# A change to a kernel

A Trainium2 kernel in Tile. Each change is traced through the code before it is run; then its result is given, and at the end why.

## The inputs

From the reference program:

~~~python
D_MODEL = 1024
BATCH = 1
SEQ = 256
DEPTH = 2
D_CONV = D_MODEL // 2
D_POOL = D_MODEL // 2
CONV_K = 31
POOL_WINDOWS = (2, 4, 8, 16)
N_POOL_GROUPS = len(POOL_WINDOWS)
POOL_GROUP = D_POOL // N_POOL_GROUPS
POOL_OUT_GROUP = D_MODEL // N_POOL_GROUPS
N_BRANCHES = 2
D_IN = 2 * D_CONV + D_POOL + N_BRANCHES * D_MODEL
N_EXPERT_GROUPS = 4
EXPERTS_PER_GROUP = 8
N_EXPERTS = N_EXPERT_GROUPS * EXPERTS_PER_GROUP
TOP_K = 2
D_EXPERT = D_MODEL // 4
N_MOD = 6
EPS = 1e-6
kernel_name = "hybrid_conformer_pool_hmoe_adaln"
_drawn_inputs = setup_inputs
def setup_inputs(seed: int = 0) -> dict:
    key = jax.random.key(seed)
    ks = jax.random.split(key, 24)
    f32 = jnp.float32
    nrm = lambda k, shape, scale: (jax.random.normal(k, shape, f32) * scale)
    return {
        "x": nrm(ks[0], (BATCH, SEQ, D_MODEL), 1.0),
        "c": nrm(ks[1], (BATCH, D_MODEL), 1.0),
        "mixer_norm_g": 1.0 + nrm(ks[2], (DEPTH, D_MODEL), 0.05),
        "w_ada": nrm(ks[3], (DEPTH, D_MODEL, N_MOD * D_MODEL), 0.5 * D_MODEL ** -0.5),
        "b_ada": nrm(ks[4], (DEPTH, N_MOD * D_MODEL), 0.02),
        "w_in": nrm(ks[5], (DEPTH, D_MODEL, D_IN), D_MODEL ** -0.5),
        "conv_w": nrm(ks[6], (DEPTH, CONV_K, D_CONV), CONV_K ** -0.5),
        "conv_b": nrm(ks[7], (DEPTH, D_CONV), 0.02),
        "conv_ln_g": 1.0 + nrm(ks[8], (DEPTH, D_CONV), 0.05),
        "conv_ln_b": nrm(ks[9], (DEPTH, D_CONV), 0.02),
        "w_conv_out": nrm(ks[10], (DEPTH, D_CONV, D_MODEL), D_CONV ** -0.5),
        "b_conv_out": nrm(ks[11], (DEPTH, D_MODEL), 0.02),
        "pool_w": nrm(ks[12], (DEPTH, N_POOL_GROUPS, POOL_GROUP, POOL_OUT_GROUP), POOL_GROUP ** -0.5),
        "pool_scale": 1.0 + nrm(ks[13], (DEPTH, D_MODEL), 0.1),
        "w_out": nrm(ks[14], (DEPTH, D_MODEL, D_MODEL), D_MODEL ** -0.5),
        "ffn_norm_g": 1.0 + nrm(ks[15], (DEPTH, D_MODEL), 0.05),
        "w_router_group": nrm(ks[16], (DEPTH, D_MODEL, N_EXPERT_GROUPS), D_MODEL ** -0.5),
        "b_router_group": nrm(ks[17], (DEPTH, N_EXPERT_GROUPS), 0.01),
        "w_router_expert": nrm(ks[18], (DEPTH, D_MODEL, N_EXPERTS), D_MODEL ** -0.5),
        "b_router_expert": nrm(ks[19], (DEPTH, N_EXPERTS), 0.01),
        "w_expert_gate": nrm(ks[20], (DEPTH, N_EXPERTS, D_MODEL, D_EXPERT), D_MODEL ** -0.5),
        "w_expert_up": nrm(ks[21], (DEPTH, N_EXPERTS, D_MODEL, D_EXPERT), D_MODEL ** -0.5),
        "w_expert_down": nrm(ks[22], (DEPTH, N_EXPERTS, D_EXPERT, D_MODEL), D_EXPERT ** -0.5),
        "final_norm_g": 1.0 + nrm(ks[23], (D_MODEL,), 0.05),
    }
def setup_inputs(seed=0):
    import zlib
    import numpy as np
    out = dict(_drawn_inputs(seed))
    spreads = {}
    factors = {'mixer_norm_g': 2.668,
     'conv_b': 5.169,
     'conv_ln_g': 3.905,
     'conv_ln_b': 7.336,
     'b_conv_out': 6.111,
     'b_router_group': 25.222,
     'b_router_expert': 19.291}
    for name, (base, spread) in spreads.items():
        noise = np.random.default_rng([zlib.crc32(name.encode()), seed]).standard_normal(out[name].shape)
        drawn = base * np.exp(spread * noise) if base else spread * noise
        out[name] = __import__('jax').numpy.asarray(drawn.astype(out[name].dtype))
    for name, factor in factors.items():
        out[name] = (out[name] * factor).astype(out[name].dtype)
    return out
~~~

## The kernel

This version passes the check below. Parts that the changes do not touch are left out, as marked.

~~~python
from contextlib import ExitStack
import concourse.bass as bass
import concourse.tile as tile
from concourse import mybir
from concourse._compat import with_exitstack
F32 = mybir.dt.float32
F32R = mybir.dt.float32r
BF = mybir.dt.bfloat16
I32 = mybir.dt.int32
U32 = mybir.dt.uint32
AF = mybir.ActivationFunctionType
OP = mybir.AluOpType
AX = mybir.AxisListType
E = mybir.EngineType
PSUM = bass.MemoryType.PSUM
P = 128
D = 1024
KC = D // P
SEQ = 256
TT = SEQ // P
DEPTH = 2
DCONV = 512
CONV_K = 31
WINDOWS = (2, 4, 8, 16)
NG = 4
EPG = 8
NE = NG * EPG
DE = 256
EPS = 1e-6
CAP = 64
SPC = 256
NCHUNK = NE * CAP // SPC
RING = 13
NSLOT = RING + 2
RC = 8 + NE
BIG = 3.0e38
LEAD = 2
START = {0: ((0, 0), 0, 1, 4, 2, 5, 3, 6, 7, (0, 1), (1, 0), (1, 1)),
         1: ((0, 0), (0, 1), 0, 1, 4, 2, 5, 3, 6, 7, (1, 0), (1, 1))}
DIV_DVE = {0, 1, 2, 3}
FILL = (8, 4, 8)
TAPS1, TAPS2 = 7, 6
ON_DVE = {2, 4, 6, 8, 30, 32, 34, 35, 36, 38}
@with_exitstack
def trunk(ctx, tc, x, c, mixer_norm_g, w_ada, b_ada, w_in, conv_w, conv_b, conv_ln_g, conv_ln_b,
# ... lines 46 to 49 left out
    cst = ctx.enter_context(tc.tile_pool(name="cst", bufs=1))
    ring = ctx.enter_context(tc.tile_pool(name="ring", bufs=RING))
    work = ctx.enter_context(tc.tile_pool(name="work", bufs=1))
    two = ctx.enter_context(tc.tile_pool(name="two", bufs=2))
    psA = ctx.enter_context(tc.tile_pool(name="psA", bufs=2, space=PSUM))
    psB = ctx.enter_context(tc.tile_pool(name="psB", bufs=2, space=PSUM))
    psT = ctx.enter_context(tc.tile_pool(name="psT", bufs=1, space=PSUM))
    psD = ctx.enter_context(tc.tile_pool(name="psD", bufs=3, space=PSUM))
    def pa(shape):
        return psA.tile(shape, F32, name="pa", tag="pa")
    def pb(shape):
        return psB.tile(shape, F32, name="pb", tag="pb")
    def pt(shape):
        return psT.tile(shape, F32, name="pt", tag="pt")
    def pd(shape):
        return psD.tile(shape, F32, name="pd", tag="pd")
# ... lines 66 to 68 left out
    tiles = {}
# ... lines 70 to 72 left out
    def plan(key, src, shape, slot=None):
        order[key] = len(stream)
        ordinal.append((ordinal[-1] if ordinal else 0) + (slot is None))
        stream.append((key, src, shape, slot))
    def trickle():
        if small:
            dst, src = small.pop(0)
            nc.sync.dma_start(out=dst, in_=src)
    def fits(i):
        key, _, _, slot = stream[i]
        if slot is None:
            return ordinal[i] - (ordinal[state["done"]] if state["done"] >= 0 else 0) <= RING
        return extra.get(slot, -1) <= state["done"] and state["mixers"] >= key[1]
    def issue():
        while state["issued"] < len(stream) and fits(state["issued"]):
            key, src, (a, b), slot = stream[state["issued"]]
            if slot is None:
                t = ring.tile([P, 2048], F32, name="wt", tag="wt")
            else:
                t = work.tile([P, 2048], F32, name="wx", tag=slot)
# ... lines 93 to 103 left out
    def need(*keys):
        return [tiles[k] for k in keys]
    finished = set()
    def done(key):
        finished.add(key)
        while state["done"] + 1 < len(stream) and stream[state["done"] + 1][0] in finished:
            state["done"] += 1
        issue()
    def plan_ada(l, m, part=range(4)):
        v = w_ada[l].rearrange("(p k) n -> p k n", k=KC)
        for i in part:
            plan(("ada", l, m, i), v[:, 2 * i:2 * i + 2, m * D:(m + 1) * D], (2, D))
    def plan_in(l, g):
        v = w_in[l].rearrange("(p k) n -> p k n", k=KC)
        for i in range(2):
            if g < 2:
                c = g * 512 + i * 256
                yield ("in", l, g, i), v[:, :, c:c + 256], (KC, 256)
            else:
                yield ("in", l, g, i), v[:, 4 * i:4 * i + 4, g * 512:(g + 1) * 512], (4, 512)
    def plan_out(l):
        for nm, w, n in (("co", w_conv_out, 2), ("wo", w_out, 4)):
            v = w[l].rearrange("(j p) n -> p j n", p=P)
            for i in range(n):
                plan((nm, l, i), v[:, 2 * i:2 * i + 2, :], (2, D))
    def plan_pair(l, e):
        ents = []
        for h in range(2):
            for j in range(2):
                ents.append((("gu", l, e + j, h),
                             tuple(w[l, e + j].rearrange("(p k) h -> p k h", k=KC)[:, 4 * h:4 * h + 4, :]
                                   for w in (w_expert_gate, w_expert_up)), (KC, DE)))
        wd = w_expert_down[l, e:e + 2].rearrange("e (j p) n -> p e j n", p=P)
        for j in range(2):
# ... lines 138 to 171 left out
    cT = cst.tile([P, KC], F32, name="cT")
    nc.scalar.dma_start(out=cT, in_=c[0].rearrange("(p k) -> p k", k=KC))
    xs = cst.tile([P, TT, D], F32, name="xs")
    for tt in range(TT):
        nc.scalar.dma_start(out=xs[:, tt, :], in_=x[0, tt * P:(tt + 1) * P, :])
    idc = cst.tile([P, P + 4], F32, name="idc")
    ident = idc[:, 2:P + 2]
    ones = cst.tile([P, P], F32, name="ones")
    tri = cst.tile([P, P], BF, name="tri")
    onesb = cst.tile([P, P], BF, name="onesb")
    Q = cst.tile([P, 2, P], F32, name="Q")
    jmp = work.tile([P, P], I32, name="jmp", tag="xn")
# ... lines 184 to 191 left out
    io32c = cst.tile([P, NE], F32, name="io32c")
    iog = cst.tile([P, NG, EPG], F32, name="iog")
    eb = cst.tile([P, NE], BF, name="eb")
    io32 = cst.tile([P, NE], F32, name="io32")
    io256 = cst.tile([P, SPC], F32, name="io256")
    ioch = cst.tile([P, NCHUNK], F32, name="ioch")
# ... lines 198 to 203 left out
    mhalf = cst.tile([P, 2], F32, name="mhalf")
    nc.vector.memset(mhalf, -0.5)
    deps = cst.tile([P, 1], F32, name="deps")
    nc.vector.memset(deps, EPS)
    rc16 = cst.tile([P, 4, 16], F32, name="rc16")
    io16 = cst.tile([P, 16], F32, name="io16")
# ... lines 210 to 214 left out
    cact = cst.tile([P, KC], F32, name="cact")
    cb = cst.tile([P, KC, 32], F32, name="cb")
    nc.scalar.activation(cact, cT, AF.Silu)
    nc.vector.tensor_copy(cb, cact[:, :, None].to_broadcast([P, KC, 32]))
    L = [{} for _ in range(DEPTH)]
    def small_ada(l):
        s = L[l]
        s["bcol"] = cst.tile([P, 6, KC], F32, name=f"bcol{l}")
        small.append((s["bcol"], b_ada[l].rearrange("(m p k) -> p m k", p=P, k=KC)))
        for nm, v in (("mg", mixer_norm_g), ("fg", ffn_norm_g)):
            s[nm] = cst.tile([P, KC], F32, name=f"{nm}{l}")
            small.append((s[nm], v[l].rearrange("(p k) -> p k", k=KC)))
        for nm in ("A1", "B1", "A2", "B2"):
            s[nm] = cst.tile([P, KC], F32, name=f"{nm}{l}")
    def small_mix(l):
        s = L[l]
        rt = work.tile([P, 2 * P + D], F32, name="rows", tag="hT")
# ... lines 232 to 242 left out
        s["wr"] = wr = work.tile([P, KC, RC], F32, name="wr")
# ... lines 244 to 246 left out
        s["br"] = work.tile([P, RC], F32, name="br")
        nc.gpsimd.memset(s["br"], -BIG)
        small.append((s["br"][:, :NG], b_router_group[l:l + 1, :].to_broadcast([P, NG])))
        small.append((s["br"][:, EPG:], b_router_expert[l:l + 1, :].to_broadcast([P, NE])))
        s["rows"] = rows
    def vec_cols(l):
        s = L[l]
        p = pt([P, 2, P])
        for i in range(2):
            nc.tensor.transpose(p[:, i, :], s["rows"][:, i, :], ident)
        col = work.tile([P, 152], F32, name="cols")
        nc.vector.tensor_copy(col[:, :124], p[:, 0, :124])
        nc.vector.tensor_copy(col[:, 124:], p[:, 1, :28])
        s["cw"] = col[:, :124].rearrange("p (k j) -> p k j", j=4)
        s["cb"], s["lg"], s["lb"] = (col[:, i:i + 4] for i in (124, 128, 132))
        s["bo"], s["ps"] = (col[:, i:i + 8] for i in (136, 144))
    def halves(v, h):
        return v.rearrange("p (m k) -> p m k", k=KC)[:, :, 4 * h:4 * h + 4]
    pending = []
    def flush(keep=None):
        held = []
        while pending:
            m, f = pending.pop(0)
            if m == keep:
                held.append((m, f))
            else:
                f()
        pending.extend(held)
    def ada_gen(l, m):
        s = L[l]
        row = m in (2, 5)
        ps = pd([P, 512])
        for i in range(4):
            w, = need(("ada", l, m, i))
            for a in range(2):
                for h in range(2):
                    j = 64 * h + 32 * a
                    nc.tensor.matmul(ps[j:j + 32, :], cb[:, 2 * i + a, :], halves(w[:, a, :], h),
                                     start=i == 0, stop=i == 3)
                    yield
            done(("ada", l, m, i))
        part = two.tile([P, 512], F32, name="part", bufs=3)
        nc.scalar.copy(part, ps)
        if row:
            pv = part.rearrange("p (m k) -> p m k", k=4)
            for h in range(2):
                r = slice(64 * h, 64 * h + 1)
                nc.gpsimd.tensor_tensor(pv[r], pv[r], halves(s["brow"][r], h), op=OP.add)
        def fin():
            if row:
                s["g1" if m == 2 else "g2"] = g = work.tile([P, D], F32, name="gb")
                for h in range(2):
                    p = pd([P, 512])
                    nc.tensor.matmul(p, Q[:, h, :], part, start=True, stop=True)
                    nc.scalar.copy(halves(g, h), p)
                return
            p = (pt if m in (0, 3) else pd)([P, 4, P])
            pk = part.rearrange("p (m k) -> p k m", k=4)
            for k in range(4):
                nc.tensor.transpose(p[:, k, :], pk[:, k, :], ident)
            nm = {0: "B1", 1: "A1", 3: "B2", 4: "A2"}[m]
            nc.vector.tensor_reduce(out=s[nm].rearrange("p (h k) -> p k h", h=2),
                                    in_=p[:, :, ::32].rearrange("p k (h a) -> p k h a", h=2), axis=AX.X, op=OP.add)
            nc.vector.tensor_tensor(s[nm], s[nm], s["bcol"][:, m, :], op=OP.add)
            if nm[0] == "A":
                nc.vector.scalar_tensor_tensor(s[nm], s[nm], 1.0, s["mg" if nm == "A1" else "fg"],
                                               op0=OP.add, op1=OP.mult)
        pending.append((m, fin))
    def square(tt, h, dst, ss):
        hs = slice(h * 512, (h + 1) * 512)
        nc.scalar.activation(dst[:, hs], xs[:, tt, hs], AF.Square, scale=float(D) ** -0.5, accum_out=ss[:, h:h + 1])
    def rms_scale(tt, ss):
        sm = two.tile([P, 1], F32, name="sm")
        nc.vector.scalar_tensor_tensor(sm, ss[:, 0:1], ss[:, 1:2], deps, op0=OP.add, op1=OP.add)
        rs = two.tile([P, 1], F32, name="rs", bufs=4)
        nc.gpsimd.tensor_tensor(rs, sm, mhalf[:, :1], op=OP.pow)
        return rs
    def transposes(tt, xn, hT, A, B):
        v = xn[:, tt, :].rearrange("p (m k) -> p k m", k=KC)
        for h in range(2):
            p = (pa if h == 0 else pb)([P, 4, P])
            for kk in range(4):
                nc.tensor.transpose(p[:, kk, :], v[:, 4 * h + kk, :], ident)
            for kk in range(4):
                k = 4 * h + kk
                dst = hT[:, k, tt * P:(tt + 1) * P]
                if kk % 2:
                    nc.scalar.activation(dst, p[:, kk, :], AF.Identity, bias=B[:, k:k + 1], scale=A[:, k:k + 1])
                else:
                    nc.vector.tensor_scalar(dst, p[:, kk, :], A[:, k:k + 1], B[:, k:k + 1],
                                            op0=OP.mult, op1=OP.add)
    def mm3(o, ah, al, bh, bl, start, stop):
        nc.tensor.matmul(o, ah, bh, start=start, stop=False, skip_group_check=True)
        nc.tensor.matmul(o, ah, bl, start=False, stop=False, skip_group_check=True)
        nc.tensor.matmul(o, al, bh, start=False, stop=stop, skip_group_check=True)
    def mixer(l, mix, norm, g1):
        s = L[l]
        xn, rss = norm
        hT = work.tile([P, 2, KC, SEQ], F32R, name="hhl", tag="big")
        for tt in range(TT):
            nc.vector.tensor_scalar(xn[:, tt, :], xs[:, tt, :], rss[tt], None, op0=OP.mult)
        hps = []
        def transpose_x():
            hps.extend((pa, pb)[kp % 2]([P, 2, SEQ]) for kp in range(4))
            for tt in range(TT):
                v = xn[:, tt, :].rearrange("p (m k) -> p k m", k=KC)
                for k in range(KC):
                    nc.tensor.transpose(hps[k // 2][:, k % 2, tt * P:(tt + 1) * P], v[:, k, :], ident)
        def modulate(kp):
            if kp % 2 == 0:
                st["ft"] = (mix, work)[kp // 2].tile([P, 4, SEQ], F32, name="hf", tag=("acc", "t1")[kp // 2])
            f = st["f", kp] = st["ft"][:, 2 * (kp % 2):2 * (kp % 2) + 2, :]
            for kk in range(2):
                k = 2 * kp + kk
                if kp == 1:
                    nc.scalar.activation(f[:, kk, :], hps[kp][:, kk, :], AF.Identity, bias=s["B1"][:, k:k + 1],
                                         scale=s["A1"][:, k:k + 1])
                else:
                    nc.vector.tensor_scalar(f[:, kk, :], hps[kp][:, kk, :], s["A1"][:, k:k + 1], s["B1"][:, k:k + 1],
                                            op0=OP.mult, op1=OP.add)
        def divide(kp):
            f = st["f", kp]
            ks = slice(2 * kp, 2 * kp + 2)
            nc.scalar.copy(hT[:, 0, ks, :], f)
            eng = nc.vector if kp in DIV_DVE else nc.gpsimd
            eng.tensor_tensor(hT[:, 1, ks, :], f, hT[:, 0, ks, :].bitcast(F32), op=OP.subtract)
        vpad = work.tile([P, 4, 30 + SEQ], F32, name="vpad")
        upad = work.tile([P, 4, 16 + SEQ], F32, name="upad", tag="gb")
        nc.gpsimd.memset(vpad[:, :, :30], 0.0)
        nc.gpsimd.memset(upad[:, :, :16], 0.0)
        st = {}
        seq = in_seq[l] + [("co", l, i) for i in range(2)] + [("wo", l, i) for i in range(4)]
        bufs = [tuple(work.tile([P, 2, 1024], F32R, name=nm, tag=tag) for nm, tag in pair)
                for pair in ((("whi0", "wh"), ("wlo0", "wl0")), (("whi1", "xn"), ("wlo1", "wl1")))]
        sp = {}
        def do_split(n, hf):
            if n >= len(seq):
                return
            w = tiles[seq[n]]
            b = w.shape[2] // 2
            if n == 19 and hf == 0:
                bufs.append(tuple(work.tile([P, 2, 1024], F32R, name=nm, tag=tag)
                                  for nm, tag in (("whi2", "X0"), ("wlo2", "hT"))))
            pair = bufs[n % 2 if n < 19 else 2]
            hi, lo = sp[n, hf] = [t[:, hf, :].rearrange("p (a b) -> p a b", b=b) for t in pair]
            wv = w[:, :, hf * b:(hf + 1) * b]
            nc.scalar.copy(hi, wv)
            eng = nc.vector if 2 * n + hf in ON_DVE else nc.gpsimd
            eng.tensor_tensor(lo, wv, hi.bitcast(F32), op=OP.subtract)
            if hf:
                done(seq[n])
        def mms(n, hf, between=None):
            hi, lo = sp.pop((n, hf))
            if n < 4:
                if hf == 0:
                    st["ps"] = [(pa, pb)[n % 2]([P, 2, SEQ])]
                cols, ks = 1, range(KC)
            else:
                if n % 2 == 0 and hf == 0:
                    st["ps"] = [(pa, pb)[bp]([P, 2, SEQ]) for bp in range(2)]
                cols, ks = 2, range(4 * (n % 2), 4 * (n % 2) + 4)
            for c in range(cols):
                o = st["ps"][0][:, hf, :] if n < 4 else st["ps"][hf][:, c, :]
                bank = hf if n < 4 else c
                for k in ks:
                    kk = k - ks[0]
                    cs = slice(c * P, (c + 1) * P)
                    mm3(o, hi[:, kk, cs], lo[:, kk, cs], hT[:, 0, k, :], hT[:, 1, k, :],
                        k == 0 and bank == 0, k == KC - 1)
                if between and c == 0:
                    between()
        def evac(n):
            if n < 4:
                js = slice(n & 2, (n & 2) + 2)
                if n % 2 == 0:
                    nc.scalar.activation(sg[:, js, :], st["ps"][0], AF.Sigmoid)
                else:
                    nc.vector.tensor_tensor(vpad[:, js, 30:], st["ps"][0], sg[:, js, :], op=OP.mult)
            elif n % 2:
                g = groups[n // 2]
                for bp in range(2):
                    p = st["ps"][bp]
                    if g == 2:
                        nc.scalar.copy(upad[:, 2 * bp:2 * bp + 2, 16:], p)
# ... lines 431 to 435 left out
        def conv(q):
            c = 0 if q < 4 else min(TAPS1 * (q - 4), 26) if q < 8 else 26 + TAPS2 * (q - 8)
            d = 0 if q < 4 else min(TAPS1 * (q - 3), 26) if q < 8 else 26 + TAPS2 * (q - 7)
            for t, j in taps[c:26 if q == 7 else d]:
                src = vpad[:, j, t:t + SEQ]
                w = s["cw"][:, t, j:j + 1]
                if t == 0:
                    nc.vector.tensor_scalar(acc[:, j, :], src, w, s["cb"][:, j:j + 1], op0=OP.mult, op1=OP.add)
                else:
                    nc.vector.scalar_tensor_tensor(acc[:, j, :], src, w, acc[:, j, :], op0=OP.mult, op1=OP.add)
        n16 = 16 + SEQ
        def pw_of(i):
            return st["pw"][:, 3:7] if i % 2 else st["pw"][:, 0:4]
        def pool_sum(i):
            if i == 0:
                st["pw"] = work.tile([P, 7, n16], F32, name="pw", tag="hT")
            prev = pw_of(i - 1) if i else upad
            d = 1 << i
            lo = (1, 3, 7, 16)[i]
            nc.gpsimd.tensor_tensor(pw_of(i)[:, i:, lo:], prev[:, i:, lo:], prev[:, i:, lo - d:n16 - d], op=OP.add)
        def pool_mean(i):
            if i == 0:
                st["pooled"] = work.tile([P, 4, SEQ], F32, name="pooled", tag="t1")
            cur = pw_of(i)
            nc.vector.scalar_tensor_tensor(st["pooled"][:, i, 16:], cur[:, i, 32:], 1.0 / WINDOWS[i], upad[:, i, 32:],
                                           op0=OP.mult, op1=OP.subtract)
            f = two.tile([P, 16], F32, name="f16")
            nc.vector.tensor_tensor(f, cur[:, i, 16:32], rc16[:, i, :], op=OP.mult)
            nc.vector.tensor_tensor(st["pooled"][:, i, :16], f, upad[:, i, 16:32], op=OP.subtract)
        def pool_out(m2):
            pw = tiles["pw", l]
            p = pd([P, 2, SEQ])
            for q in range(2):
                nc.tensor.matmul(p[:, q, :], pw[:, m2, q * P:(q + 1) * P], st["pooled"][:, m2, :],
                                 start=True, stop=True)
            for q in range(2):
                m = 2 * m2 + q
                nc.vector.scalar_tensor_tensor(st["mixed"][:, m, :], p[:, q, :], s["ps"][:, m:m + 1],
                                               st["mixed"][:, m, :], op0=OP.mult, op1=OP.mult)
        def total(src):
            t = two.tile([P, 2, SEQ], F32, name="lt", tag="part", bufs=3)
            nc.vector.tensor_tensor(t, src[:, :2, :], src[:, 2:, :], op=OP.add)
            nc.vector.tensor_tensor(t[:, 0, :], t[:, 0, :], t[:, 1, :], op=OP.add)
            return t[:, 0, :]
        def ln_a():
            t = total(acc)
            pm = pd([P, SEQ])
            nc.tensor.matmul(pm, ones, t, start=True, stop=True)
            nc.vector.scalar_tensor_tensor(acc, pm[:, None, :].to_broadcast([P, 4, SEQ]), -1.0 / DCONV, acc,
                                           op0=OP.mult, op1=OP.add)
            sq = work.tile([P, 4, SEQ], F32, name="sq", tag="vpad")
            nc.scalar.activation(sq, acc, AF.Square)
            st["sq"] = total(sq)
        def ln_b():
# ... lines 490 to 493 left out
            ve = two.tile([P, TT], F32, name="ve")
            nc.vector.tensor_scalar(ve, pv, 1.0 / DCONV, EPS, op0=OP.mult, op1=OP.add)
            rs = two.tile([P, TT], F32, name="rs2")
            nc.gpsimd.tensor_tensor(rs, ve, mhalf, op=OP.pow)
            rb = work.tile([P, TT, P], F32, name="rb", tag="vpad")
# ... lines 499 to 501 left out
        def ln_c():
# ... lines 503 to 506 left out
            ah = work.tile([P, 4, SEQ], F32R, name="ah", tag="vpad")
            al = work.tile([P, 4, SEQ], F32R, name="al", tag="t1")
# ... lines 509 to 515 left out
        with tc.manual_schedule(engines={E.PE, E.DVE, E.Activation, E.Pool}):
# ... lines 517 to 524 left out
            sg = work.tile([P, 4, SEQ], F32, name="sg", tag="t1")
            acc = mix.tile([P, 4, SEQ], F32, name="acc")
            for n in range(14):
                if n == 6:
                    st["mixed"] = work.tile([P, 8, SEQ], F32, name="mixed", tag="X0")
                if n == 10:
                    st["ga"] = work.tile([P, 8, SEQ], F32, name="ga", tag="hT")
                for hf in range(2):
                    mms(n, hf, ln_b if (n, hf) == (13, 1) else None)
                    if n == 0 and hf == 1:
                        vec_cols(l)
                    if n == 11:
# ... lines 537 to 544 left out
                    conv(2 * n + hf)
                    if hf == 0 and 7 <= n <= 10:
                        pool_mean(n - 7)
                    do_split(n + 2, hf)
                    if hf == 0 and 6 <= n <= 9:
                        pool_sum(n - 6)
                if n == 12:
# ... lines 552 to 555 left out
                if n == 0:
                    for _ in g1:
                        pass
                if n == 7 and l + 1 < DEPTH:
                    small_ada(l + 1)
            for _ in lates:
                pass
            mhl = work.tile([P, 2, 8, SEQ], F32R, name="mhl", tag="big")
            ah, al = st["ah"], st["al"]
            cps = [(pa if q % 2 == 0 else pb)([P, 2, SEQ]) for q in range(4)]
            mt4 = mix.tile([P, 4, SEQ], F32, name="mt4", tag="acc")
            def mixed_a(m2):
                for q in (2 * m2, 2 * m2 + 1):
                    t = mt4[:, q % 4, :]
                    nc.vector.scalar_tensor_tensor(t, cps[q // 2][:, q % 2, :], s["bo"][:, q:q + 1], st["ga"][:, q, :],
                                                   op0=OP.add, op1=OP.mult)
                    nc.gpsimd.tensor_tensor(t, st["mixed"][:, q, :], t, op=OP.add)
            def mixed_b(m2):
                for q in (2 * m2, 2 * m2 + 1):
                    t = mt4[:, q % 4, :]
                    nc.scalar.copy(mhl[:, 0, q, :], t)
                    nc.vector.tensor_tensor(mhl[:, 1, q, :], t, mhl[:, 0, q, :].bitcast(F32), op=OP.subtract)
            for i in range(2):
                for m in range(8):
                    hi, lo = sp[14 + i, m // 4]
                    ms = slice(m % 4 * P, (m % 4 + 1) * P)
                    for jj in range(2):
                        j = 2 * i + jj
                        mm3(cps[m // 2][:, m % 2, :], hi[:, jj, ms], lo[:, jj, ms], ah[:, j, :], al[:, j, :],
                            j == 0 and m % 2 == 0, j == 3)
                    if i == 1 and m % 2:
                        mixed_a(m // 2)
                        if m > 1:
# ... lines 589 to 591 left out
                if i == 0:
                    flush()
            ps = [[pd([P, 512]), pd([P, 512])], [pd([P, 512]), pt([P, 512])]]
            def out_mm(i, tt, hs=range(2)):
                ts = slice(tt * P, (tt + 1) * P)
                for h in hs:
                    hi, lo = sp[16 + i, h]
                    for mm in range(2):
                        m = 2 * i + mm
                        mm3(ps[tt][h], mhl[:, 0, m, ts], mhl[:, 1, m, ts], hi[:, mm, :], lo[:, mm, :], m == 0, m == 7)
            def out_add(tt, hs=range(2)):
                for h in hs:
                    hs = slice(h * 512, (h + 1) * 512)
                    t = two.tile([P, 512], F32, name="ot", tag="part", bufs=3)
                    nc.vector.tensor_tensor(t, ps[tt][h], s["g1"][:, hs], op=OP.mult)
                    nc.vector.tensor_tensor(xs[:, tt, hs], xs[:, tt, hs], t, op=OP.add)
            for i in range(2):
# ... lines 609 to 618 left out
    def router_prep(l):
        s = L[l]
        b2 = work.tile([P, KC, RC], F32, name="b2", tag="t1")
        nc.vector.tensor_tensor(b2, s["wr"], s["B2"][:, :, None].to_broadcast([P, KC, RC]), op=OP.mult)
        b2s = two.tile([P, RC], F32, name="b2s", bufs=1)
        nc.vector.tensor_reduce(out=b2s, in_=b2.rearrange("p k e -> p e k"), axis=AX.X, op=OP.add)
        p = pd([P, RC])
        nc.tensor.matmul(p, ones, b2s, start=True, stop=True)
        s["lb2"] = work.tile([P, RC], F32, name="lb2")
        nc.vector.tensor_tensor(s["lb2"], p, s["br"], op=OP.add)
        nc.vector.tensor_tensor(s["wr"], s["wr"], s["A2"][:, :, None].to_broadcast([P, KC, RC]), op=OP.mult)
    def route(l, moe, out_mm, out_add):
        s = L[l]
        xT = work.tile([P, KC, SEQ], F32, name="xT", tag="wl1")
        xhl = work.tile([P, 2, TT, D], F32R, name="xhl", tag="big")
        scr = work.tile([P, TT, D], F32, name="scr", tag="xn")
        rtile = work.tile([P, 4 * (30 + SEQ)], F32, name="rtile", tag="vpad")
        rtop = [0]
        def rt(name, shape, dt=F32):
            n = 1
            for d in shape[1:]:
                n *= d
            w = n // 2 if dt == BF else n
            v = rtile[:, rtop[0]:rtop[0] + w]
            rtop[0] += w
            if dt != F32:
                v = v.bitcast(dt)
            return v.rearrange(*{2: ("p a -> p a",), 3: ("p (a b) -> p a b",), 4: ("p (a b c) -> p a b c",)}[len(shape)],
                               **dict(zip("abc"[:len(shape) - 2], shape[1:-1])))
# ... lines 648 to 656 left out
        O = rt("O", [P, TT, 2, NE])
# ... lines 658 to 661 left out
        slot = rt("slot", [P, TT, 2])
        G2 = work.tile([P, 2, TT, SPC], F32R, name="G2", tag="t1")
# ... lines 664 to 666 left out
        def fill(n):
            while n and gens:
                if next(gens[0], 0) == 0:
                    gens.pop(0)
                else:
                    n -= 1
        sss = [two.tile([P, 2], F32, name="ss") for _ in range(TT)]
        tps, rps = {}, {}
        def trans(tt):
            v = xs[:, tt, :].rearrange("p (m k) -> p k m", k=KC)
            tps[tt] = [pa([P, 4, P]), pb([P, 4, P])]
            for h in range(2):
                for kk in range(4):
                    nc.tensor.transpose(tps[tt][h][:, kk, :], v[:, 4 * h + kk, :], ident)
        def evac(tt):
            ts = slice(tt * P, (tt + 1) * P)
            nc.scalar.copy(xT[:, :4, ts], tps[tt][0])
            nc.vector.tensor_copy(xT[:, 4:, ts], tps[tt][1])
        def xn_hi(tt, a):
            if a:
                nc.scalar.copy(xhl[:, 0, tt, :], scr[:, tt, :])
            else:
                nc.scalar.activation(scr[:, tt, :], xs[:, tt, :], AF.Identity, scale=rss[tt])
        def xn_lo(tt, h):
            hs = slice(h * 512, (h + 1) * 512)
            nc.gpsimd.tensor_tensor(xhl[:, 1, tt, hs], scr[:, tt, hs], xhl[:, 0, tt, hs].bitcast(F32), op=OP.subtract)
        def router(tt):
            p = rps[tt] = pa([P, RC])
            for k in range(KC):
                nc.tensor.matmul(p, xT[:, k, tt * P:(tt + 1) * P], s["wr"][:, k, :], start=k == 0, stop=k == KC - 1)
        def topk_a(tt):
            p = rps[tt]
            nc.vector.scalar_tensor_tensor(lg[:, tt, :], p, rss[tt], s["lb2"], op0=OP.mult, op1=OP.add)
            nc.vector.max(out=gm[:, tt, :], in_=lg[:, tt, :EPG])
            nc.vector.max_index(out=gx[:, tt, :], in_max=gm[:, tt, :], in_values=lg[:, tt, :EPG])
            nc.vector.tensor_copy(gi[:, tt:tt + 1], gx[:, tt, 0:1])
            nc.vector.tensor_scalar(pen[:, tt, :], iog.rearrange("p g e -> p (g e)"), gi[:, tt:tt + 1], -BIG,
                                    op0=OP.not_equal, op1=OP.mult)
        def topk_b(tt):
            nc.vector.tensor_tensor(lm[:, tt, :], lg[:, tt, EPG:], pen[:, tt, :], op=OP.add)
            nc.vector.max(out=em[:, tt, :], in_=lm[:, tt, :])
            nc.vector.max_index(out=ex[:, tt, :], in_max=em[:, tt, :], in_values=lm[:, tt, :])
            nc.vector.tensor_copy(ei[:, tt, :], ex[:, tt, 0:2])
            nc.vector.tensor_tensor(O[:, tt], io32[:, None, :].to_broadcast([P, 2, NE]),
                                    ei[:, tt, :, None].to_broadcast([P, 2, NE]), op=OP.is_equal)
            nc.vector.tensor_tensor(O12[:, tt, :], O[:, tt, 0], O[:, tt, 1], op=OP.add)
        def count(tt):
            rp.append(pb([P, NE]))
            nc.tensor.matmul(rp[tt], onesb, eb, start=True, stop=False)
            for t2 in range(tt):
                nc.tensor.matmul(rp[tt], onesb, O12[:, t2, :], start=False, stop=False)
            nc.tensor.matmul(rp[tt], tri, O12[:, tt, :], start=False, stop=True)
        def place(tt):
            nc.vector.tensor_tensor(ov[:, tt, :], rp[tt], io32c, op=OP.is_ge)
            nc.vector.scalar_tensor_tensor(px[:, tt, :], ov[:, tt, :], 4096.0, rp[tt], op0=OP.mult, op1=OP.add)
            nc.vector.tensor_tensor(po[:, tt], O[:, tt], px[:, tt, None, :].to_broadcast([P, 2, NE]), op=OP.mult)
            nc.vector.tensor_reduce(out=slot[:, tt, :], in_=po[:, tt], axis=AX.X, op=OP.add)
            onehot(G2[:, 0], tt, slot[:, tt, :])
        XT = work.tile([P, KC, SPC], F32, name="XT", tag="wl0")
        gps = []
        def gather(tt):
            if tt == 0:
                gps.extend(f([P, 2, SPC]) for f in (pa, pa, pd, pd))
            for k in range(KC):
                for q in range(2):
                    nc.tensor.matmul(gps[k // 2][:, k % 2, :],
                                     xhl[:, q, tt, :].rearrange("p (m k) -> p k m", k=KC)[:, k, :], G2[:, 0, tt, :],
                                     start=tt + k % 2 + q == 0, stop=tt + q == 2, skip_group_check=True)
                if tt and k % 2:
                    for j in (k - 1, k):
                        dst, src = XT[:, j, :], gps[k // 2][:, j % 2, :]
# ... lines 738 to 762 left out
        s["brow"] = work.tile([P, D], F32, name="brow", tag="hT")
# ... lines 764 to 776 left out
        xn_hi(1, 1)
        xn_lo(1, 0)
        xn_lo(1, 1)
        count(0)
        place(0)
        fill(3)
        router(1)
        topk_a(1)
        topk_b(1)
        fill(FILL[0])
        gather(0)
        fill(FILL[1])
        softmax(l, r)
        count(1)
        place(1)
        fill(FILL[2])
        gather(1)
        return r
    def onehot(G, tt, sl):
        nc.vector.tensor_scalar(G[:, tt, :], io256, sl[:, 0:1], None, op0=OP.is_equal)
        nc.vector.scalar_tensor_tensor(G[:, tt, :], io256, sl[:, 1:2], G[:, tt, :].bitcast(F32),
                                       op0=OP.is_equal, op1=OP.add)
    def softmax(l, r):
        rt, O, lg, gm, lm, em = (r[k] for k in ("rt", "O", "lg", "gm", "lm", "em"))
        ge = rt("ge", [P, TT, NG])
        nc.vector.tensor_tensor(ge, lg[:, :, :NG], gm[:, :, 0:1].to_broadcast([P, TT, NG]), op=OP.subtract)
        em2 = rt("em2", [P, TT, NE])
        nc.vector.tensor_tensor(em2, lm, em[:, :, 0:1].to_broadcast([P, TT, NE]), op=OP.subtract)
        pe = rt("pe", [P, TT, 2])
        nc.vector.tensor_tensor(pe, em[:, :, 0:2], em[:, :, 0:1].to_broadcast([P, TT, 2]), op=OP.subtract)
        for t in (ge, em2, pe):
            nc.scalar.activation(t, t, AF.Exp)
        dm = rt("dm", [P, 1])
        nc.scalar.activation(dm, pe[:, 0, 0:1], AF.Silu)
        r.update(ge=ge, em2=em2, pe=pe)
    def weights(l, r):
        rt, O, ge, em2, pe = (r[k] for k in ("rt", "O", "ge", "em2", "pe"))
        slc = rt("slc", [P, TT, 2, NCHUNK])
        nc.vector.tensor_tensor(slc, r["slot"][:, :, :, None].to_broadcast([P, TT, 2, NCHUNK]),
                                ioch[:, None, None, :].to_broadcast([P, TT, 2, NCHUNK]), op=OP.subtract)
        pg = rt("pg", [P, TT, 1])
        nc.vector.tensor_reduce(out=pg, in_=ge, axis=AX.X, op=OP.add)
        nc.vector.reciprocal(pg, pg)
        es = rt("es", [P, TT, 1])
        nc.vector.tensor_reduce(out=es, in_=em2, axis=AX.X, op=OP.add)
        nc.vector.reciprocal(es, es)
        nc.vector.tensor_tensor(pe, pe, es.to_broadcast([P, TT, 2]), op=OP.mult)
        dn = rt("dn", [P, TT, 1])
        nc.vector.tensor_tensor(dn, pe[:, :, 0:1], pe[:, :, 1:2], op=OP.add)
        nc.vector.reciprocal(dn, dn)
        nc.vector.tensor_tensor(pe, pe, pg.to_broadcast([P, TT, 2]), op=OP.mult)
        wt = rt("wt", [P, TT, 2])
        nc.vector.tensor_tensor(wt, pe, dn.to_broadcast([P, TT, 2]), op=OP.mult)
        comb = rt("comb", [P, TT, NE])
        wov = rt("wov", [P, TT, NE])
        tmp = rt("tmp", [P, TT, NE])
        for j, dst in ((0, comb), (1, tmp)):
            nc.vector.tensor_tensor(dst, O[:, :, j], wt[:, :, j:j + 1].to_broadcast([P, TT, NE]), op=OP.mult)
        nc.vector.tensor_tensor(comb, comb, tmp, op=OP.add)
        nc.vector.tensor_tensor(wov, r["ov"], comb, op=OP.mult)
        ct = pd([P, NE])
        for tt in range(TT):
            nc.tensor.matmul(ct, onesb, r["O12"][:, tt, :], start=tt == 0, stop=tt == TT - 1)
        cm = rt("cm", [P, 1])
        nc.vector.tensor_reduce(out=cm, in_=ct, axis=AX.X, op=OP.max)
        fl = rt("fl", [P, 1], I32)
        nc.vector.tensor_scalar(fl, cm, float(CAP), None, op0=OP.is_gt)
        r.update(slc=slc, comb=comb, wov=wov, fl=fl)
    def overflow(l, r, moe):
        s = L[l]
        eng = [E.PE, E.Activation, E.DVE, E.Pool]
        flag = nc.values_load(r["fl"][0:1, 0:1], engines=eng, min_val=0, max_val=1)
        with tc.If(flag > 0):
            xn = work.tile([P, TT, D], F32, name="xo", tag="wl1")
            hT = work.tile([P, KC, SEQ], F32, name="hT")
            for tt in range(TT):
                nc.vector.tensor_tensor(xn[:, tt, :], r["xhl"][:, 0, tt, :].bitcast(F32), r["xhl"][:, 1, tt, :].bitcast(F32),
                                        op=OP.add)
                transposes(tt, xn, hT, s["A2"], s["B2"])
            for e in range(NE):
                ps = [pb([P, 2, DE]) for _ in range(TT)]
                for i, wsrc in enumerate((w_expert_gate, w_expert_up)):
                    w = work.tile([P, KC, DE], F32, name="wgu", tag="wl1")
                    nc.gpsimd.dma_start(out=w, in_=wsrc[l, e].rearrange("(p k) h -> p k h", k=KC))
                    for tt in range(TT):
                        for k in range(KC):
                            nc.tensor.matmul(ps[tt][:, i, :], hT[:, k, tt * P:(tt + 1) * P], w[:, k, :],
                                             start=k == 0, stop=k == KC - 1)
                wd = work.tile([P, 2, D], F32, name="wd", tag="wl1")
                nc.gpsimd.dma_start(out=wd, in_=w_expert_down[l, e].rearrange("(j p) n -> p j n", p=P))
                for tt in range(TT):
                    p = ps[tt]
                    sl = moe.tile([P, DE], F32, name="sl")
                    nc.scalar.activation(sl, p[:, 0, :], AF.Silu)
                    ac = sl
                    nc.vector.scalar_tensor_tensor(ac, sl, r["wov"][:, tt, e:e + 1], p[:, 1, :],
                                                   op0=OP.mult, op1=OP.mult)
                    q = pt([P, 2, P])
                    for h in range(2):
                        nc.tensor.transpose(q[:, h, :], ac[:, h * P:(h + 1) * P], ident)
                    aT = moe.tile([P, 2, P], F32, name="aT")
                    nc.vector.tensor_copy(aT, q)
                    for n in range(2):
                        ns = slice(n * 512, (n + 1) * 512)
                        o = pd([P, 512])
                        for h in range(2):
                            nc.tensor.matmul(o, aT[:, h, :], wd[:, h, ns], start=h == 0, stop=h == 1)
                        t = two.tile([P, 512], F32, name="ot", tag="part", bufs=3)
                        nc.vector.tensor_tensor(t, o, s["g2"][:, ns], op=OP.mult)
                        nc.vector.tensor_tensor(xs[:, tt, ns], xs[:, tt, ns], t, op=OP.add)
    def experts(l, r, moe):
        s = L[l]
        xhl = r["xhl"]
        nb = NE // 2
        XTs, Gs, GTs, wss, ys = {}, {}, {}, {}, {}
        def chunk(ch):
            if ch < NCHUNK:
                Gs[ch] = r["G2"][:, ch % 2]
                XTs[ch] = work.tile([P, KC, SPC], F32, name="XT", tag=f"wl{ch % 2}")
                for tt in range(TT):
                    onehot(Gs[ch], tt, r["slc"][:, tt, :, ch])
        def gather(ch, kp):
            if ch >= NCHUNK:
                return
            p = pa([P, 2, SPC])
            for kk in range(2):
                k = 2 * kp + kk
                i = 0
                for tt in range(TT):
                    for q in range(2):
                        nc.tensor.matmul(p[:, kk, :], xhl[:, q, tt, :].rearrange("p (m k) -> p k m", k=KC)[:, k, :],
                                         Gs[ch][:, tt, :], start=i == 0, stop=i == 3)
                        i += 1
            for kk in range(2):
                k = 2 * kp + kk
                nc.scalar.activation(XTs[ch][:, k, :], p[:, kk, :], AF.Identity, bias=s["B2"][:, k:k + 1],
                                     scale=s["A2"][:, k:k + 1])
        def prep(b):
            if b >= nb:
                return
            G, so = Gs[b // 2], (b % 2) * P
            W = P + 2
            for tt in range(TT):
                nc.vector.tensor_copy(idc[:, tt * W:tt * W + 2], r["comb"][:, tt, 2 * b:2 * b + 2])
            q = pt([P, TT * W])
            for tt in range(TT):
                nc.tensor.matmul(q[:, tt * W:(tt + 1) * W], G[:, tt, so:so + P].bitcast(F32),
                                 idc[:, 2 * tt:2 * tt + W], start=True, stop=True)
            wss[b] = moe.tile([P, 1], F32, name="ws", bufs=2)
            for j in range(2):
                js = slice(64 * j, 64 * j + 64)
                nc.vector.tensor_reduce(out=wss[b][js], in_=q[js, j::2 * P + 2], axis=AX.X, op=OP.add)
            GTs[b] = moe.tile([P, TT, P], F32R, name="GT", bufs=2)
            nc.vector.tensor_copy(GTs[b], q[:, 2:2 * P + 2].rearrange("p (a c) -> p a c", c=P))
        def scatter(b, part):
            if b < 0:
                return
            h, tt = divmod(part, 2)
            hs = slice(h * 512, (h + 1) * 512)
            o = outs[part] = (pa if b == nb - 2 and part > 1 else pd)([P, 512])
            nc.tensor.matmul(o, GTs[b][:, tt, :], ys[b][0][:, hs], start=True, stop=False)
            nc.tensor.matmul(o, GTs[b][:, tt, :], ys[b][1][:, hs], start=False, stop=True)
        def add(b, part):
            if b < 0:
                return
            h, tt = divmod(part, 2)
            hs = slice(h * 512, (h + 1) * 512)
            nc.vector.tensor_tensor(xs[:, tt, hs], xs[:, tt, hs], outs.pop(part), op=OP.add)
        def down(b, n):
            wd = need(*(("ed", l, 2 * b + j) for j in range(2)))
            ns = slice(n * 512, (n + 1) * 512)
            if b < nb - 1:
                wv = [w[:, :, ns] for w in wd]
            else:
                wv = [wd[n][:, j] for j in range(2)]
            o = pd([P, 512])
            for h in range(2):
                for j in range(2):
                    nc.tensor.matmul(o[64 * j:64 * j + 64, :], aTs[b][:, h, 64 * j:64 * j + 64], wv[j][:, h, :],
                                     start=h == 0, stop=h == 1)
            downs[n] = o
        def gain(b, n):
            y = downs["y", n] = two.tile([P, 512], F32, name="y", tag="part", bufs=3)
            nc.vector.tensor_tensor(y, downs.pop(n), s["g2"][:, n * 512:(n + 1) * 512], op=OP.mult)
            nc.scalar.copy(ys[b][0][:, n * 512:(n + 1) * 512], y)
        def rest(b, n):
            yh, yl = (v[:, n * 512:(n + 1) * 512] for v in ys[b])
            nc.vector.tensor_tensor(yl, downs.pop(("y", n)), yh.bitcast(F32), op=OP.subtract)
        outs, downs = {}, {}
        aTs = {}
        def blocks():
          with tc.manual_schedule(engines={E.PE}):
            for b in range(nb):
                if b == 4:
                    overflow(l, r, moe)
                if b % 2 == 0:
                    chunk(b // 2 + 1)
                p = pb([P, 2, DE])
                so = (b % 2) * P
                XT = XTs[b // 2]
                for h in range(2):
                    w = need(*(("gu", l, 2 * b + j, h) for j in range(2)))
                    for kk in range(4):
                        k = 4 * h + kk
                        for j in range(2):
                            nc.tensor.matmul(p[64 * j:64 * j + 64], XT[:, k, so + 64 * j:so + 64 * j + 64],
                                             w[j][:, :, kk, :], start=k == 0, stop=k == KC - 1)
                    for j in range(2):
                        done(("gu", l, 2 * b + j, h))
                    if b == 0 and h:
                        prep(0)
                        r["fill"](100)
                        flush()
                sl = moe.tile([P, DE], F32, name="sl", bufs=1)
                nc.scalar.activation(sl, p[:, 0, :], AF.Silu)
                nc.vector.scalar_tensor_tensor(sl, sl, wss[b], p[:, 1, :], op0=OP.mult, op1=OP.mult)
                scatter(b - 1, 0)
                gather(b // 2 + 1, 2 * (b % 2))
                scatter(b - 1, 1)
                q = pt([P, 2, P])
                for h in range(2):
                    nc.tensor.transpose(q[:, h, :], sl[:, h * P:(h + 1) * P], ident)
                aTs[b] = moe.tile([P, 2, P], F32, name="aT", bufs=1)
                nc.vector.tensor_copy(aTs[b], q)
                add(b - 1, 0)
                add(b - 1, 1)
                scatter(b - 1, 2)
                gather(b // 2 + 1, 2 * (b % 2) + 1)
                scatter(b - 1, 3)
                add(b - 1, 2)
                add(b - 1, 3)
                prep(b + 1)
                yhl = work.tile([P, 2, D], F32R, name="yhl", tag="xn")
                ys[b] = (yhl[:, 0, :], yhl[:, 1, :])
                if b == nb - 1:
                    break
                for n in range(2):
                    down(b, n)
                    gain(b, n)
                    rest(b, n)
                for j in range(2):
                    done(("ed", l, 2 * b + j))
                if b == 5 and l + 1 < DEPTH:
                    small_mix(l + 1)
                if l + 1 == DEPTH and b in (5, 9):
                    final_gain(b)
          with tc.manual_schedule(engines={E.PE, E.DVE, E.Activation, E.Pool}):
            b = nb - 1
            xn = work.tile([P, TT, D], F32, name="xn", tag="X0")
            sss = [two.tile([P, 2], F32, name="ss") for _ in range(TT)]
            rss = []
            for n in range(2):
                down(b, n)
                done(("ed", l, 2 * b + n))
            gain(b, 0)
            rest(b, 0)
            gain(b, 1)
            scatter(b, 0)
            scatter(b, 1)
            add(b, 0)
            rest(b, 1)
            add(b, 1)
            for tt in range(TT):
                square(tt, 0, xn[:, tt, :], sss[tt])
            for tt in range(TT):
                scatter(b, 2 + tt)
                add(b, 2 + tt)
            for tt in range(TT):
                if l + 1 == DEPTH:
                    nc.gpsimd.tensor_tensor(xn[:, tt, :512], xs[:, tt, :512], fin_g["b"][:, :512], op=OP.mult)
                square(tt, 1, xn[:, tt, :], sss[tt])
            for tt in range(TT):
                rss.append(rms_scale(tt, sss[tt]))
            if l + 1 == DEPTH:
                finish(xn, rss)
          return xn, rss
        Gs[0], XTs[0] = r["G2"][:, 0], r["XT"]
        weights(l, r)
        return blocks
    fin_g = {}
    def final_gain(b):
        if b == 5:
            fz = work.tile([P, 2, D], F32, name="fz", tag="hT")
            fin_g["row"], fin_g["b"] = fz[:, 0, :], fz[:, 1, :]
            nc.gpsimd.memset(fin_g["row"], 0.0)
            nc.scalar.dma_start(out=fin_g["row"][0:1, :], in_=final_norm_g.rearrange("(a n) -> a n", a=1))
        else:
            for h in range(2):
                p = pd([P, 512])
                nc.tensor.matmul(p, Q[:, 0, :], fin_g["row"][:, h * 512:(h + 1) * 512], start=True, stop=True)
                nc.scalar.copy(fin_g["b"][:, h * 512:(h + 1) * 512], p)
    def finish(xn, rss):
        h0, h1 = slice(0, 512), slice(512, 1024)
        for tt in range(TT):
            nc.scalar.activation(xn[:, tt, h0], xn[:, tt, h0], AF.Identity, scale=rss[tt])
            nc.vector.scalar_tensor_tensor(xn[:, tt, h1], xs[:, tt, h1], rss[tt], fin_g["b"][:, h1],
                                           op0=OP.mult, op1=OP.mult)
            for hs in (h0, h1):
                nc.sync.dma_start(out=out[0, tt * P:(tt + 1) * P, hs], in_=xn[:, tt, hs])
# ... lines 1076 to 1078 left out
    xn = work.tile([P, TT, D], F32, name="xn", tag="X0")
    rss = []
    for tt in range(TT):
        ss = two.tile([P, 2], F32, name="ss")
# ... lines 1083 to 1086 left out
    for l in range(DEPTH):
# ... lines 1088 to 1092 left out
        for _ in range(4 * lead[l]):
            next(g1)
        with tc.tile_pool(name=f"mix{l}", bufs=1) as mix:
            outs = mixer(l, mix, norm, g1)
        with tc.tile_pool(name=f"moe{l}", bufs=1) as moe:
            with tc.manual_schedule(engines={E.PE, E.DVE, E.Activation, E.Pool}):
                r = route(l, moe, *outs)
                blocks = experts(l, r, moe)
            norm = blocks()
_INS = ['x', 'c', 'mixer_norm_g', 'w_ada', 'b_ada', 'w_in', 'conv_w', 'conv_b', 'conv_ln_g', 'conv_ln_b',
# ... lines 1103 to 1105 left out
_OUTS = [((1, SEQ, D), 'float32')]
def kernel(**inputs):
# ... lines 1108 to 1112 left out
    for name in _INS:
        a = _np.ascontiguousarray(inputs[name])
        arrays[f"in_{name}_dram"] = a
        args.append(nc.dram_tensor(f"in_{name}_dram", a.shape, mybir.dt.from_np(a.dtype), kind="ExternalInput").ap())
    for i, (shape, dtype) in enumerate(_OUTS):
        dt = mybir.dt.from_np(_np.dtype(dtype))
        args.append(nc.dram_tensor(f"out_{i}_dram", shape, dt, kind="ExternalOutput").ap())
# ... lines 1120 to 1124 left out
~~~

## The check

Each version is built for the chip and then run in the instruction-level simulator with its race detector on. The run must end, and the outputs must be finite and agree with the reference within bounds. A version can fail by a data race, a semaphore race, a deadlock, NaN or inf, wrong values, a read of memory that it has not written, or a refusal by the build. The simulator fills memory that was never written with NaN and refuses most reads of bytes that still belong to an earlier tile. Tile gives a tile its slot at its first write; tiles of one tag take their slots in the order in which the code first writes them, while other ready work may be reordered; a deadlock over slots is found when the kernel is built. The race detector takes semaphore waits and drains, with what follows from them, as order. Queue order serves between TensorE's matmuls and transposes, except in the row-tile case below; on another engine it does not order a compute instruction's write after an earlier compute instruction's read, whatever the distance. It also counts as data races, when nothing orders them, two engines on one PSUM bank and 32-partition quadrant, reads included; two matmuls from different row tiles of one tiling mode into one bank and quadrant; and two Pool instructions in which different Q7 cores both read or both write the same 16 partitions, the cores being counted from each operand's start partition. A wait on an engine's compute instruction covers its earlier compute instructions. Most reads of SBUF or PSUM bytes last written under another tensor's name are refused, padding included.

## Change 1, to the kernel above

~~~diff
--- before.py
+++ after.py
@@ -854,7 +854,7 @@
                                         op=OP.add)
                 transposes(tt, xn, hT, s["A2"], s["B2"])
             for e in range(NE):
-                ps = [pb([P, 2, DE]) for _ in range(TT)]
+                ps = [pa([P, 2, DE]) for _ in range(TT)]
                 for i, wsrc in enumerate((w_expert_gate, w_expert_up)):
                     w = work.tile([P, KC, DE], F32, name="wgu", tag="wl1")
                     nc.gpsimd.dma_start(out=w, in_=wsrc[l, e].rearrange("(p k) h -> p k h", k=KC))
@@ -967,9 +967,7 @@
         def blocks():
           with tc.manual_schedule(engines={E.PE}):
             for b in range(nb):
-                if b == 4:
-                    overflow(l, r, moe)
-                if b % 2 == 0:
+                if b % 2 == 0 and b != 4:
                     chunk(b // 2 + 1)
                 p = pb([P, 2, DE])
                 so = (b % 2) * P
@@ -987,6 +985,9 @@
                         prep(0)
                         r["fill"](100)
                         flush()
+                if b == 4:
+                    overflow(l, r, moe)
+                    chunk(b // 2 + 1)
                 sl = moe.tile([P, DE], F32, name="sl", bufs=1)
                 nc.scalar.activation(sl, p[:, 0, :], AF.Silu)
                 nc.vector.scalar_tensor_tensor(sl, sl, wss[b], p[:, 1, :], op0=OP.mult, op1=OP.mult)
~~~

### Trace

1. Hunks in order.
   - Hunk 1: `ps` in `overflow` goes from tag `pb` to tag `pa`. Both have two bufs, and the shape `[P, 2, DE]` F32 stays.
   - Hunk 2: at b == 4, `overflow` and `chunk(3)` leave the head of the loop. Other even b keep `chunk` there.
   - Hunk 3: both return after the gate/up matmuls and their `done` calls, before `sl`. Bank `p` (pb), `sl`, tag `wl1` and G2[:, 1] are affected.

2. Does `ps` fit its new bank? 2 * 256 * 4 = 2048 bytes, exactly one bank. The gate half runs k = 0..7 and closes before the up half starts. The up start clears `has_written` bits, not data (the Trainium skill's PSUM page), so the finished gate sums survive. Operands and engines are unchanged.

3. Are two `pa` slots free inside the If? The last users before it are `gather(2, 2)` and `gather(2, 3)` at b = 3. Each is drained by `nc.scalar.activation(XTs[ch][:, k, :], p[:, kk, :]...` in that trip. `transposes` then takes one `pa` per tt, read by the `dst` writes. For e = 0, `ps[0]` and `ps[1]` take both slots, with nothing else on `pa` in the expert body. At e = 1, and likewise up to e = 31, they wait for the previous `sl` and `scalar_tensor_tensor` reads. Those depend only on earlier PE work, so there is no cycle.

4. `p` of b = 4 is now live across the If. Who else wants `pb`? Only `transposes`, through `(pa if h == 0 else pb)([P, 4, P])`, once for each of two tt. `p` holds one slot, and p of b = 3 was read long before. tt = 0 takes the other slot; tt = 1 needs it again after four evacuations. Had hunk 1 been absent, two `pb` banks for `ps` plus `p` would need three.

5. Could tt = 1 instead be bound to `p`'s slot by strict rotation? That would close a cycle, since `p`'s readers follow the If. Slots are allocated from a free pool, so the released slot serves. The route supports this partly: `gather(0)` holds two `pd` banks until `gather(1)` while `fill(4)` and `fill(8)` advance ada generators that draw `pd`. Eleven yields precede by the printed fills and twelve follow, against sixteen per generator. A boundary falls inside unless left-out fills shift it. The point is closed by the allocator, with some doubt left.

6. Is `p` complete and untouched? All eight k steps ended with `stop=k == KC - 1`. Within the If, PE writes go to `pa`, the other `pb` slot, `pt` and `pd`, all different banks. ACT and DVE read `p` afterwards under Tile's waits, whether or not the If is taken.

7. SBUF tag `wl1`: `xo`, `wgu` and `wd` use it. XTs[1] had it, last read by b = 3's matmuls. XTs[3], allocated in `chunk(3)`, takes it only at its first write in `gather(3, 0)`, still after `overflow`. The b = 4 matmuls read XTs[2], tag `wl0`, which `overflow` does not use and which b = 5 can still read.

8. Does `chunk(3)` come early enough? It writes Gs[3] and allocates XTs[3]. The first use is `gather(b // 2 + 1, 2 * (b % 2))` at b = 4, below the new place. `scatter(3, 0)` precedes it and reads GTs[3], not Gs. Gs[3] is G2[:, 1], formerly Gs[1], last read by `prep(3)` at b = 2. `prep(4)` and `prep(5)` use Gs[2]. `slc` was written by `weights`.

9. `moe` tags: `sl` of b = 3 was read by its transposes, and `sl` of b = 4 is allocated after the If. `aT` of b = 3 was consumed by `down(3, n)`, and aTs[4] comes later. No single-slot tile is held across.
   `pt`: the q of `prep(4)` was drained at b = 3 by the `wss` reduce and the `GTs` copy. The `scatter` and `down` banks on `pd` are drained too; outs of block 3 start only after the If.

10. Tag `hT`: `brow` served the g2 generator, finished in `route`. `fz` and `rows` arrive at b = 5. Unchanged order.

11. `done(("gu", l, 8 + j, h))` now runs before the If, so `issue()` may start weight DMAs earlier in the trace. Ring slots being refilled have their matmul readers already traced. `overflow` loads its own weights through `work` and reads no ring tile. The body of `issue` is partly left out; nothing printed ties it to `wl1` or `hT`.

12. Values: `overflow` reads `xhl`, `wov`, A2, B2 and g2, and adds to `xs`. `add(3, ...)` still follows it, and `down(3, ...)` still precedes it. The sum order into `xs` is the same as before.

13. Weighing: no fault was met. The riskiest new access is the second `pb` transposes bank beside the live `p`; it closes through `(pa if h == 0 else pb)([P, 4, P])` needing one bank at a time from a free pool, and through `ps` having moved to `pa`. Were that wrong, the result would be a slot deadlock at build. The forecast is a pass.

Verdict before the run: it passes the check (chance of passing: 82 in 100).

### Result

The version deadlocked.

~~~text
DeadlockException: Deadlock detected!
Tile vpad_6418 (needed by I-6420, InstMemset from kernel.py::375) is waiting for a slot of tag 'vpad' (without tag= or offset=, a tile's tag is its name) of pool 'work' (bufs=1); all of that tag's slots are held by rtile_1680.
Tile upad_6419 (needed by I-6421, InstMemset from kernel.py::376) is waiting for a slot of tag 'gb' of pool 'work' (bufs=1); all of that tag's slots are held by gb_2063.
Tile pb_2532 (needed by I-2519, BassTileConditionalBlock from kernel.py::849) is waiting for a slot of tag 'pb' (without tag= or offset=, a tile's tag is its name) of pool 'psB' (bufs=2); only 1 of that tag's slots is held (by pb_2479), but this control-flow block can't start until as many are free as its body uses.
Tile wx_5200 (needed by I-5201, InstDMACopy from kernel.py::98) is waiting for a slot of tag 'X0' of pool 'work' (bufs=1); all of that tag's slots are held by wx_2275.
Tile wx_5203 (needed by I-5204, InstDMACopy from kernel.py::98) is waiting for a slot of tag 'wh' of pool 'work' (bufs=1); all of that tag's slots are held by wx_2285.
Tile wt_5215 (needed by I-5216, InstDMACopy from kernel.py::98) is waiting for a slot of tag 'wt' (without tag= or offset=, a tile's tag is its name) of pool 'ring' (bufs=13); all of that tag's slots are held by wt_2287, wt_2365, wt_2368, wt_2380, wt_2383, wt_2393, wt_2395, wt_2473, wt_2476, wt_2488, wt_2491, wt_2501, wt_2503.
If the tiles on a line above must be live at the same time, raise bufs= for their tag or give some of them another tag.
  line 1121, in kernel: with tile.TileContext(nc) as tc:
~~~

## Trying a fix

The `pb` line is the root: `pb_2532` is needed by the conditional block of line 849, and `pb_2479` holds one of the two slots. That holder fits `p = pb([P, 2, DE])` of b == 4. Hunks 2 and 3 put the block between `p`'s matmuls and its readers, `sl` and `scalar_tensor_tensor`. `transposes` inside the block still draws two `pb` tiles, one per tt. The block starts only once as many slots are free as its body uses, so reuse after the first evacuation does not lower its demand. It waits for `p`, whose readers come after it. Steps 4 and 5 judged slots one tile at a time. The other lines follow behind this stall. The repair must leave `pb` unused in the block; hunk 1 already cleared `ps`, and `pa` has both slots free there.

~~~diff
--- before.py
+++ after.py
@@ -325,5 +325,5 @@
         v = xn[:, tt, :].rearrange("p (m k) -> p k m", k=KC)
         for h in range(2):
-            p = (pa if h == 0 else pb)([P, 4, P])
+            p = pa([P, 4, P])
             for kk in range(4):
                 nc.tensor.transpose(p[:, kk, :], v[:, 4 * h + kk, :], ident)
~~~

The block then uses no `pb`, so `p` may stay live across it. Its demand on `pa` stays at both slots, freed by the activations after `gather(2, 2)` and `gather(2, 3)`. Four transpose banks now rotate through `pa`, each evacuated without needing a later one, and `ps` follows. The bank size is unchanged. A left-out caller of `transposes`, or a DMA issued earlier into a tag the block uses, is the remaining risk; neither seems likely. Chance of passing: 88 in 100.

The patched version passed the check.

The run confirms that taking `pb` out of the block ends the deadlock; the patched version was not run on a chip, and the result does not show whether the `tc.If` branch was taken. The patch cures the fault and keeps the whole change. It gives up the alternation of `transposes` between `pa` and `pb`, so all four of its banks share two slots. Giving h == 1 the tag `pt` is another place to mend, not tried. The try's words that the repair "must leave `pb` unused in the block" ask too much: beside `p` one `pb` slot is free, so by the rule in the message a body that uses one `pb` slot could start too.

## Why change 1 failed

The deciding rule comes from the message: a control-flow block starts once as many slots of a tag are free as its body uses. A slot that the body would free on the way therefore does not count. Before the change, `overflow` ran before `p` of b == 4 was allocated, and the readers of the previous trip's `p` stood ahead of it. Both slots could come free, although `transposes` and `ps` used the tag.

On a chip. The build stops while the instructions are being ordered, so no program exists and nothing reaches a chip.

The trace in hindsight. Step 5 went wrong. It asked about `p`'s slot, then closed the point with "Slots are allocated from a free pool, so the released slot serves". That takes a slot released inside the `tc.If` body as meeting the block's own entry condition. Its support, counting yields around `gather(0)` and the `pd` banks, concerns code outside any control-flow block.

Step 4 had the needed numbers: `p` live, two `pb` allocations in `transposes`, two bufs. The sum to make was the body's two plus the one held across it, three against two. Step 4 applied such a sum only to `ps`, and let tt = 1 count on reuse inside the block.

Step 13 repeated the error with "needing one bank at a time". It did name the access that failed and the form of failure, a slot deadlock at build. Step 3's finding that two `pa` slots come free agrees with the patched version.

To carry over. When a `tc.If` block stands between a tile's first write and its last reads, whether the block or the tile was moved there, count for that tile's tag every allocation in the body, called helpers such as `transposes` included, up to bufs. Where the body does not use the tile held across the block, those slots must be free at entry beside it, even where the body uses them one after another.
